# Reworked start-up of the encoder kernel: gain broadcast through the tensor engine, start-up loads spread over two DMA queues, and issue-order hints for the first norms, weight splits and table set-up

A Trainium2 kernel in Tile, reviewed for correctness before it was run.

## The reference

~~~python
import math
import jax, jax.numpy as jnp
from jax import lax
import numpy as np
D_MODEL = 1024
BATCH = 1
SEQ = 256
DEPTH = 1
DEC_BATCH = 1
DEC_SEQ = 512
PAST_LEN = 128
PLE_DIM = 256
N_ATTN_HEADS = 8
ATTN_HEAD_DIM = 64
ATTN_WIDTH = N_ATTN_HEADS * ATTN_HEAD_DIM
DILATED_PATTERNS = ((128, 1), (512, 4), (2048, 16))
REL_BUCKETS = 32
REL_MAX_DISTANCE = 1024
SSD_HEADS = 8
SSD_HEAD_DIM = 64
SSD_INNER = SSD_HEADS * SSD_HEAD_DIM
SSD_GROUPS = 2
SSD_STATE = 128
SSD_CONV = 5
SSD_CHUNK = 128
CONV_DIM = SSD_INNER + 2 * SSD_GROUPS * SSD_STATE
MIX_WIDTH = ATTN_WIDTH + SSD_INNER
IN_PROJ = 3 * ATTN_WIDTH + SSD_INNER + CONV_DIM + 2 * SSD_HEADS
PROJ_SPLITS = (ATTN_WIDTH, 2 * ATTN_WIDTH, 3 * ATTN_WIDTH, 3 * ATTN_WIDTH + SSD_INNER, 3 * ATTN_WIDTH + SSD_INNER + CONV_DIM)
N_EXPERTS = 16
EXPERT_FF = 2816
CAPACITY_FACTOR = 2
EPS = 1e-6
kernel_name = 'hybrid_dilated_ssd_expert_choice_encoder'
def _rmsnorm(x, g):
    xf = x.astype(jnp.float32)
    y = xf * lax.rsqrt(jnp.mean(xf * xf, axis=-1, keepdims=True) + EPS)
    return (y * g.astype(jnp.float32)).astype(x.dtype)
def _t5_bucket(rel):
    half = REL_BUCKETS // 2
    max_exact = half // 2
    n = np.abs(rel)
    large = max_exact + (np.log(np.maximum(n, 1) / max_exact) / math.log(REL_MAX_DISTANCE / max_exact) * (half - max_exact)).astype(np.int32)
    large = np.minimum(large, half - 1)
    return (np.where(rel > 0, half, 0) + np.where(n < max_exact, n, large)).astype(np.int32)
def _dilated_band_attention(q, k, v, rel_bias, window, dilation):
    b, s, h, e = q.shape
    half = window // (2 * dilation)
    blk = half
    n = s // dilation
    nb = -(-n // blk)
    npad = nb * blk
    def to_sub(a):
        a = a.reshape(b, n, dilation, h, e).transpose(0, 2, 1, 3, 4)
        return jnp.pad(a, ((0, 0), (0, 0), (0, npad - n), (0, 0), (0, 0)))
    def band(a):
        a = jnp.pad(to_sub(a), ((0, 0), (0, 0), (blk, blk), (0, 0), (0, 0))).reshape(b, dilation, nb + 2, blk, h, e)
        return jnp.concatenate([a[:, :, :-2], a[:, :, 1:-1], a[:, :, 2:]], axis=3)
    qb = to_sub(q).reshape(b, dilation, nb, blk, h, e)
    kb, vb = band(k), band(v)
    qi = np.arange(blk)[:, None]
    ki = np.arange(3 * blk)[None, :]
    off = ki - blk - qi
    u = np.arange(nb)[:, None, None] * blk - blk + ki[None]
    mask = (np.abs(off) <= half)[None] & (u >= 0) & (u < n)
    bias = rel_bias[_t5_bucket(off * dilation)].astype(jnp.float32).transpose(2, 0, 1)
    logits = jnp.einsum('bdnqhe,bdnkhe->bdnhqk', qb, kb) * (ATTN_HEAD_DIM ** -0.5) + bias
    logits = jnp.where(mask[:, None], logits, -jnp.inf)
    m = jnp.max(logits, axis=-1, keepdims=True)
    pexp = jnp.exp(logits - m)
    ssum = jnp.sum(pexp, axis=-1, keepdims=True)
    out = jnp.einsum('bdnhqk,bdnkhe->bdnqhe', pexp, vb) / ssum[..., 0].transpose(0, 1, 2, 4, 3)[..., None]
    lse = (m + jnp.log(ssum))[..., 0].transpose(0, 1, 2, 4, 3)
    out = out.reshape(b, dilation, npad, h, e)[:, :, :n].transpose(0, 2, 1, 3, 4).reshape(b, s, h, e)
    lse = lse.reshape(b, dilation, npad, h)[:, :, :n].transpose(0, 2, 1, 3).reshape(b, s, h)
    return out, lse
def _dilated_mixture(q, k, v, rel_bias):
    q, k, v = (a.astype(jnp.float32) for a in (q, k, v))
    outs, lses = [], []
    for window, dilation in DILATED_PATTERNS:
        o, l = _dilated_band_attention(q, k, v, rel_bias, window, dilation)
        outs.append(o)
        lses.append(l)
    w = jax.nn.softmax(jnp.stack(lses), axis=0)
    return jnp.sum(w[..., None] * jnp.stack(outs), axis=0)
def _ssd_scan(x, dt, A, bm, cm):
    b, s, h, p = x.shape
    g, n = bm.shape[2], bm.shape[3]
    r = h // g
    l = SSD_CHUNK
    c = s // l
    xdt = (x * dt[..., None]).reshape(b, c, l, g, r, p)
    a = (dt * A).reshape(b, c, l, g, r).transpose(0, 3, 4, 1, 2)
    a_cum = jnp.cumsum(a, axis=-1)
    bc = bm.reshape(b, c, l, g, n)
    cc = cm.reshape(b, c, l, g, n)
    seg = a_cum[..., :, None] - a_cum[..., None, :]
    tril = np.tril(np.ones((l, l), dtype=bool))
    decay = jnp.exp(jnp.where(tril, seg, -jnp.inf))
    cb = jnp.einsum('bclgn,bcsgn->bgcls', cc, bc)
    y_diag = jnp.einsum('bgcls,bgrcls,bcsgrp->bclgrp', cb, decay, xdt)
    decay_states = jnp.exp(a_cum[..., -1:] - a_cum)
    states = jnp.einsum('bclgn,bgrcl,bclgrp->bcgrpn', bc, decay_states, xdt)
    chunk_decay = jnp.exp(a_cum[..., -1])
    def step(hstate, inp):
        st, dec = inp
        return hstate * dec[..., None, None] + st, hstate
    h0 = jnp.zeros((b, g, r, p, n), jnp.float32)
    _, h_in = lax.scan(step, h0, (states.transpose(1, 0, 2, 3, 4, 5), chunk_decay.transpose(3, 0, 1, 2)))
    y_off = jnp.einsum('bclgn,cbgrpn,bgrcl->bclgrp', cc, h_in, jnp.exp(a_cum))
    return (y_diag + y_off).reshape(b, s, h, p)
def _ssd_mixer(z, xbc, dt_raw, conv_w, conv_b, dt_bias, a_log, d_skip, g_norm):
    b, s, _ = z.shape
    xbc = lax.conv_general_dilated(xbc, conv_w[:, None, :].astype(xbc.dtype), (1,), [(SSD_CONV // 2, SSD_CONV // 2)],
                                   dimension_numbers=('NWC', 'WIO', 'NWC'), feature_group_count=CONV_DIM)
    xbc = jax.nn.silu(xbc + conv_b.astype(xbc.dtype)).astype(jnp.float32)
    xs, bm, cm = jnp.split(xbc, [SSD_INNER, SSD_INNER + SSD_GROUPS * SSD_STATE], axis=-1)
    xs = xs.reshape(b, s, SSD_HEADS, SSD_HEAD_DIM)
    bm = bm.reshape(b, s, SSD_GROUPS, SSD_STATE)
    cm = cm.reshape(b, s, SSD_GROUPS, SSD_STATE)
    dt = jax.nn.softplus(dt_raw.astype(jnp.float32).reshape(b, s, 2, SSD_HEADS) + dt_bias.astype(jnp.float32))
    A = -jnp.exp(a_log.astype(jnp.float32))
    y_fwd = _ssd_scan(xs, dt[:, :, 0], A[0], bm, cm)
    flip = lambda a: a[:, ::-1]
    y_bwd = flip(_ssd_scan(flip(xs), flip(dt[:, :, 1]), A[1], flip(bm), flip(cm)))
    y = y_fwd + y_bwd + d_skip.astype(jnp.float32)[:, None] * xs
    y = y.reshape(b, s, SSD_INNER) * jax.nn.silu(z.astype(jnp.float32))
    yg = y.reshape(b, s, SSD_GROUPS, SSD_INNER // SSD_GROUPS)
    yg = yg * lax.rsqrt(jnp.mean(yg * yg, axis=-1, keepdims=True) + EPS)
    return (yg.reshape(b, s, SSD_INNER) * g_norm.astype(jnp.float32)).astype(z.dtype)
def _expert_choice_ffn(h, w_router, w_gate, w_up, w_down):
    t = h.shape[0]
    cap = max(1, CAPACITY_FACTOR * t // N_EXPERTS)
    aff = jax.nn.softmax((h @ w_router).astype(jnp.float32), axis=-1)
    gate, idx = lax.top_k(aff.T, cap)
    xs = h[idx]
    def expert(args):
        xe, wg, wu, wd = args
        return (jax.nn.silu(xe @ wg) * (xe @ wu)) @ wd
    ye = lax.map(expert, (xs, w_gate, w_up, w_down)) * gate[..., None].astype(h.dtype)
    return jnp.zeros_like(h).at[idx.reshape(-1)].add(ye.reshape(-1, h.shape[1]))
def _layer(x, pe, rel_bias, g_mix, w_in, conv_w, conv_b, dt_bias, a_log, d_skip, g_ssd, w_out,
           g_ffn, w_router, w_gate, w_up, w_down, g_pg, w_pg, w_ple, g_ple):
    b, s, _ = x.shape
    h = _rmsnorm(x, g_mix)
    proj = h @ w_in
    q, k, v, z, xbc, dt_raw = jnp.split(proj, PROJ_SPLITS, axis=-1)
    heads = lambda a: a.reshape(b, s, N_ATTN_HEADS, ATTN_HEAD_DIM)
    attn = _dilated_mixture(heads(q), heads(k), heads(v), rel_bias).reshape(b, s, ATTN_WIDTH).astype(x.dtype)
    ssd = _ssd_mixer(z, xbc, dt_raw, conv_w, conv_b, dt_bias, a_log, d_skip, g_ssd)
    x = x + jnp.concatenate([attn, ssd], axis=-1) @ w_out
    hn = _rmsnorm(x, g_ffn)
    x = x + _expert_choice_ffn(hn.reshape(b * s, D_MODEL), w_router, w_gate, w_up, w_down).reshape(b, s, D_MODEL)
    e = _rmsnorm(pe @ w_ple, g_ple)
    gate = jax.nn.sigmoid(_rmsnorm(x, g_pg) @ w_pg)
    return x + gate * e
def _trunk(x, p, rel_bias, g_mix, w_in, conv_w, conv_b, dt_bias, a_log, d_skip, g_ssd, w_out,
           g_ffn, w_router, w_gate, w_up, w_down, g_pg, w_pg, w_ple, g_ple, g_final):
    for i in range(DEPTH):
        x = _layer(x, p[i], rel_bias, g_mix[i], w_in[i], conv_w[i], conv_b[i], dt_bias[i], a_log[i], d_skip[i],
                   g_ssd[i], w_out[i], g_ffn[i], w_router[i], w_gate[i], w_up[i], w_down[i], g_pg[i], w_pg[i],
                   w_ple[i], g_ple[i])
    return _rmsnorm(x, g_final)
def setup_inputs(seed: int = 0) -> dict:
    key = jax.random.key(seed)
    ks = jax.random.split(key, 24)
    f32 = jnp.float32
    nrm = lambda k, shape, scale: jax.random.normal(k, shape, f32) * scale
    gain = lambda k, shape: 1.0 + 0.05 * jax.random.normal(k, shape, f32)
    dt0 = jnp.exp(jax.random.uniform(ks[10], (DEPTH, 2, SSD_HEADS), f32, math.log(1e-3), math.log(1e-1)))
    return {
        'x_prompt': nrm(ks[0], (BATCH, SEQ, D_MODEL), 1.0),
        'x_sample': nrm(ks[1], (DEC_BATCH, DEC_SEQ, D_MODEL), 1.0),
        'p_prompt': nrm(ks[2], (DEPTH, BATCH, SEQ, PLE_DIM), 1.0),
        'p_sample': nrm(ks[3], (DEPTH, DEC_BATCH, DEC_SEQ, PLE_DIM), 1.0),
        'rel_bias': nrm(ks[4], (REL_BUCKETS, N_ATTN_HEADS), 0.2),
        'g_mix': gain(ks[5], (DEPTH, D_MODEL)),
        'w_in': nrm(ks[6], (DEPTH, D_MODEL, IN_PROJ), D_MODEL ** -0.5),
        'conv_w': nrm(ks[7], (DEPTH, SSD_CONV, CONV_DIM), SSD_CONV ** -0.5),
        'conv_b': nrm(ks[8], (DEPTH, CONV_DIM), 0.02),
        'dt_bias': dt0 + jnp.log(-jnp.expm1(-dt0)),
        'a_log': jnp.log(jax.random.uniform(ks[9], (DEPTH, 2, SSD_HEADS), f32, 1.0, 16.0)),
        'd_skip': gain(ks[11], (DEPTH, SSD_HEADS)),
        'g_ssd': gain(ks[12], (DEPTH, SSD_INNER)),
        'w_out': nrm(ks[13], (DEPTH, MIX_WIDTH, D_MODEL), MIX_WIDTH ** -0.5),
        'g_ffn': gain(ks[14], (DEPTH, D_MODEL)),
        'w_router': nrm(ks[15], (DEPTH, D_MODEL, N_EXPERTS), D_MODEL ** -0.5),
        'w_gate': nrm(ks[16], (DEPTH, N_EXPERTS, D_MODEL, EXPERT_FF), D_MODEL ** -0.5),
        'w_up': nrm(ks[17], (DEPTH, N_EXPERTS, D_MODEL, EXPERT_FF), D_MODEL ** -0.5),
        'w_down': nrm(ks[18], (DEPTH, N_EXPERTS, EXPERT_FF, D_MODEL), EXPERT_FF ** -0.5),
        'g_pg': gain(ks[19], (DEPTH, D_MODEL)),
        'w_pg': nrm(ks[20], (DEPTH, D_MODEL, D_MODEL), D_MODEL ** -0.5),
        'w_ple': nrm(ks[21], (DEPTH, PLE_DIM, D_MODEL), PLE_DIM ** -0.5),
        'g_ple': gain(ks[22], (DEPTH, D_MODEL)),
        'g_final': gain(ks[23], (D_MODEL,)),
    }
def reference(x_prompt, x_sample, p_prompt, p_sample, rel_bias, g_mix, w_in, conv_w, conv_b, dt_bias, a_log,
              d_skip, g_ssd, w_out, g_ffn, w_router, w_gate, w_up, w_down, g_pg, w_pg, w_ple, g_ple, g_final):
    y_prompt = _trunk(x_prompt, p_prompt, rel_bias, g_mix, w_in, conv_w, conv_b, dt_bias, a_log, d_skip, g_ssd,
                      w_out, g_ffn, w_router, w_gate, w_up, w_down, g_pg, w_pg, w_ple, g_ple, g_final)
    y_sample = _trunk(x_sample, p_sample, rel_bias, g_mix, w_in, conv_w, conv_b, dt_bias, a_log, d_skip, g_ssd,
                      w_out, g_ffn, w_router, w_gate, w_up, w_down, g_pg, w_pg, w_ple, g_ple, g_final)
    return (y_prompt, y_sample)
_drawn_inputs = setup_inputs
def setup_inputs(seed=0):
    import zlib
    import numpy as np
    out = dict(_drawn_inputs(seed))
    spreads = {}
    factors = {'rel_bias': 3.078, 'd_skip': 2.88, 'g_pg': 7.25, 'g_ple': 2.845, 'conv_b': 3.048}
    for name, (base, spread) in spreads.items():
        noise = np.random.default_rng([zlib.crc32(name.encode()), seed]).standard_normal(out[name].shape)
        drawn = base * np.exp(spread * noise) if base else spread * noise
        out[name] = __import__('jax').numpy.asarray(drawn.astype(out[name].dtype))
    for name, factor in factors.items():
        out[name] = (out[name] * factor).astype(out[name].dtype)
    return out
~~~

## The kernel before

This version passed the check below.

Parts that the change does not touch are left out, as marked.

~~~python
import math
from contextlib import ExitStack
import numpy as np
import concourse.bass as bass
import concourse.tile as tile
from concourse import mybir
from concourse._compat import with_exitstack
F32 = mybir.dt.float32
BF16 = mybir.dt.bfloat16
F32R = mybir.dt.float32r
I32 = mybir.dt.int32
U32 = mybir.dt.uint32
AF = mybir.ActivationFunctionType
ALU = mybir.AluOpType
AX = mybir.AxisListType
PSUM = bass.MemoryType.PSUM
DRAM = bass.MemoryType.DRAM
P = 128
D = 1024
KD = D // P
NT = 6
T = NT * P
GROUPS = ((2, 4), (0, 2))
H = 8
HD = 64
W = 512
FF = 2816
NE = 16
CAPS = (64, 32)
NB = 3
FR = FF // 2
FC = FR // 4
DC = D // 4
KF = FR // P
PLE = 256
EPS = 1e-6
TD = 511
NEG = -1.0e30
# ... lines 39 to 43 left out
class Stream:
    def __init__(self, nc, items):
        self.nc, self.items = nc, items
        self.free_raw, self.free_pairs, self.raw, self.hl = [], [], {}, {}
        self.n_dma = self.n_split = self.n_use = 0
        self.retired, self.joining = None, (None, [])
    def add(self, pool, n_raw, n_pairs=0):
        self.free_raw += [(pool, f"r{i}") for i in range(n_raw)]
        self.free_pairs += [((pool, f"h{i}"), (pool, f"l{i}")) for i in range(n_pairs)]
        self.pump()
    def join(self, pool):
        self.joining = pool, []
    def retire(self, pool):
        self.free_raw = [s for s in self.free_raw if s[0] is not pool]
        self.retired = pool
    def tile(self, slot, i, dtype):
        k, n = self.items[i][1:]
        t = slot[0].tile([P, 2048], dtype, tag=slot[1], bufs=1, name="ws")
        return t[:, :k * n].rearrange("p (k n) -> p k n", k=k)
    def pump(self):
        while self.free_raw and self.n_dma < len(self.items):
            s = self.free_raw.pop(0)
            t = self.tile(s, self.n_dma, F32)
            self.nc.sync.dma_start(t, self.items[self.n_dma][0])
            self.raw[self.n_dma] = t, s
            self.n_dma += 1
    def split(self):
        i = self.n_split
        if i >= self.n_dma or not self.free_pairs:
            return False
        pair = self.free_pairs.pop(0)
        hi, lo = (self.tile(s, i, F32R) for s in pair)
        raw, s = self.raw.pop(i)
        self.nc.scalar.activation(hi, raw, AF.Copy)
        self.nc.vector.tensor_tensor(lo, raw, hi, op=ALU.subtract)
        self.hl[i] = (hi, lo), pair
        self.n_split += 1
        if s[0] is self.joining[0]:
            self.joining[1].append(s)
            if len(self.joining[1]) == 2:
                self.free_pairs.append(tuple(self.joining[1]))
                self.joining = None, []
        elif s[0] is not self.retired:
            self.free_raw.append(s)
        self.pump()
        return True
    def ahead(self, n):
        while self.n_split < self.n_use + n and self.split():
            pass
# ... lines 93 to 100 left out
class Feed:
    SLOT = FR
# ... lines 103 to 109 left out
    def tile(self, slot, n, dtype=F32):
        return slot[0].tile([P, self.SLOT], dtype, tag=slot[1], bufs=1, name="wf")[:, :n]
    def pump(self):
        while self.slots and self.n_dma < len(self.items):
            slot = self.slots.pop(0)
            src = self.items[self.n_dma]
            t = self.tile(slot, src.shape[-1])
            self.nc.sync.dma_start(t, src)
            self.held[self.n_dma] = t, slot
            self.n_dma += 1
# ... lines 120 to 125 left out
    def take(self, n, dtype=F32):
        return self.tile(self.slots.pop(0), n, dtype)
@with_exitstack
def block_kernel(ctx, tc, x_prompt, x_sample, p_prompt, p_sample, rel_bias, g_mix, w_in, conv_w, conv_b, dt_bias,
# ... lines 130 to 132 left out
    S, Q = Group(0), Group(1)
    def rows(prompt, sample, t):
        return prompt[t * P:(t + 1) * P, :] if t < 2 else sample[(t - 2) * P:(t - 1) * P, :]
    x_rows = lambda t: rows(x_prompt[0], x_sample[0], t)
    p_rows = lambda t: rows(p_prompt[0, 0], p_sample[0, 0], t)
    N_B, N_C, N_D, PLE_A = 8, 11, 6, 4
    y_rows = lambda t: rows(y_prompt[0], y_sample[0], t)
    def row_bcast(v, n):
        return bass.AP(tensor=v.tensor, offset=v.offset, ap=[[0, P], [1, n]])
    def pool(name, side):
        return tc.alloc_tile_pool(name=name, bufs=1, side=side, reuse_waits="tile")
    def cols(w, c0, n):
        return w[:, c0:c0 + n].rearrange("(k p) c -> p k c", p=P), w.shape[0] // P, n
    def halves(w, c0, n):
        k = 2048 // n
        return [cols(w[r:r + k * P, :], c0, n) for r in range(0, w.shape[0], k * P)]
    proj_xbc = [cols(w_in[0], 2048 + 256 * c, 256) for c in range(4)]
    proj_xbc.insert(1, cols(w_in[0], 3072, 16))
# ... lines 151 to 154 left out
    items.append((w_ple[0].rearrange("(k p) c -> p k c", p=P), 2, D))
    ws = Stream(nc, items)
    def ups(e, r):
        return [w[0, e, P * k:P * (k + 1), FR * r:FR * (r + 1)] for k in range(KD) for w in (w_gate, w_up)]
    def downs(e, r):
        return [w_down[0, e, FR * r + P * k:FR * r + P * (k + 1), :] for k in range(KF)]
# ... lines 161 to 163 left out
    for e in range(NE):
        for r in range(2):
            order += ups(e, r) + (downs(e - 1 + r, 1 - r) if e + r else [])
    order += downs(NE - 1, 1) + [w_pg[0][k * P:(k + 1) * P, :] for k in range(KD)]
    wf = Feed(nc, order)
    cpool = pool("consts", "left")
# ... lines 170 to 172 left out
    dram = ctx.enter_context(tc.tile_pool(name="dram", bufs=1, space=DRAM))
    psum = ctx.enter_context(tc.tile_pool(name="psum", bufs=1, space=PSUM))
    def bank(tag, bufs):
        return psum.tile([P, 512], F32, tag=tag, bufs=bufs, name=tag)
    pA = lambda: bank("pA", 2)
    pB = lambda: bank("pB", 3)
    pT = lambda: bank("pT", 2)
    pO = lambda: bank("pO", 1)
    masks = cpool.tile([P, 6, P], F32, name="masks")
    ident, u_le, u_ge, m_gt, m_lt, ones = (masks[:, i, :] for i in range(6))
    mhalf = cpool.tile([P, 2], F32, name="mhalf")
    rowc = cpool.tile([P, 19], F32, name="rowc")
    feat = cpool.tile([P, 48], F32, name="feat")
    dtb = cpool.tile([P, 2 * H], F32, name="dtb")
    a_neg = cpool.tile([P, 2 * H], F32, name="a_neg")
    dsk = cpool.tile([P, H], F32, name="dsk")
    wr = cpool.tile([P, KD, NE], F32, name="wr")
    gates = cpool.tile([P, NB, NE], F32, name="gates")
    quart = cpool.tile([P, NB, NE], I32, name="quart")
    tbl = dram.tile([H, 1024], F32, name="tbl")
    tbl_rep = dram.tile([H, P, 1024], F32, name="tbl_rep")
    for g in (S, Q):
        g.hn_d, g.acc_d = (dram.tile([4 * g.n, DC], F32, name=f"{x}{g.i}") for x in ("hn_d", "acc_d"))
        g.hn_rows, g.acc_rows = (x.rearrange("(t j) c -> t (j c)", j=4) for x in (g.hn_d, g.acc_d))
    def mm3(out, st, mv, first, last):
        (sh, sl), (mh, ml) = st, mv
        nc.tensor.matmul(out, lhsT=sh, rhs=mh, start=first, stop=False)
        nc.tensor.matmul(out, lhsT=sh, rhs=ml, start=False, stop=False)
        nc.tensor.matmul(out, lhsT=sl, rhs=mh, start=False, stop=last)
    def rstd_of(p, ss, n, width):
        r = p.tile([P, n], F32, tag="rstd", bufs=3, name="rstd")
        nc.vector.tensor_scalar(r, ss, 1.0 / width, EPS, op0=ALU.mult, op1=ALU.add)
        nc.gpsimd.tensor_tensor(r, r, mhalf[:, :n], op=ALU.pow)
        return r
    def sumsq(p, src, scr):
        ss = p.tile([P, 1], F32, tag="ss", bufs=3, name="ss")
        nc.scalar.activation(scr, src, AF.Square, accum_out=ss)
        return ss
    def transposes(src, k0, k, n=P, bank=None):
        p = (bank or pT)()
        for j in range(k):
            nc.tensor.transpose(p[:, j * n:(j + 1) * n], src[:, (k0 + j) * P:(k0 + j + 1) * P], ident[:n, :n])
        return p[:, :k * n].rearrange("p (j q) -> p j q", j=k)
    def split_to(hi, lo, src):
        nc.scalar.activation(hi, src, AF.Copy)
        nc.vector.tensor_tensor(lo, src, hi, op=ALU.subtract)
    def heads(ap):
        return ap.rearrange("p (h e) -> p h e", e=HD)
    def bc(ap, n):
        return ap.unsqueeze(2).to_broadcast([ap.shape[0], ap.shape[1], n])
    pending, later = [], []
# ... lines 224 to 231 left out
    def drive(dense, side, per, keep=3):
        due = 0.0
        for unit, evac in dense:
            flush()
            due += per
            while due >= 1.0:
                due -= 1.0
                next(side, None)
            unit()
            pending.append(evac)
            ws.ahead(keep)
    def chain(*gens):
        for gn in gens:
            yield from gn
    def beside(*gens):
        gens = list(gens)
        while gens:
            for gn in gens[:]:
                if next(gn, gens) is gens:
                    gens.remove(gn)
            yield
    def norm(x, gm, scr):
        r = rstd_of(cpool, sumsq(cpool, x, scr), 1, D)
        nc.vector.scalar_tensor_tensor(x, x, r, gm, op0=ALU.mult, op1=ALU.mult)
    def turn_in(g, t, xn, k0):
        h_ap, l_ap = g.hT(k0, slice(t * P, (t + 1) * P))
        split_to(h_ap, l_ap, transposes(xn, k0, 4))
    def feat_units(g, m_list, evac):
        st, tok = {}, slice(0, g.n)
        for u, (m, n) in enumerate(m_list):
            res = {}
            def unit(u=u, m=m, n=n, res=res):
                if u == 0:
                    st["i"], st["w"] = ws.get()
                wh, wl = st["w"]
                res["o"] = o = pA()[:n, :g.n]
                for k in range(KD):
                    mm3(o, (wh[:, k, m:m + n], wl[:, k, m:m + n]), g.hk(k, tok), k == 0, k == KD - 1)
                if u == len(m_list) - 1:
                    ws.free(st["i"])
            yield unit, lambda res=res, m=m: evac(m, res["o"])
    def tok_units(g, evac):
        st = {}
        for t in range(g.nt):
            res = {}
            def unit(t=t, res=res):
                if t == 0:
                    st["i"], st["w"] = ws.get()
                wh, wl = st["w"]
                res["o"] = o = pA()[:, :256]
                for k in range(KD):
                    mm3(o, g.hk(k, slice(t * P, (t + 1) * P)), (wh[:, k, :], wl[:, k, :]), k == 0, k == KD - 1)
                if t == g.nt - 1:
                    ws.free(st["i"])
            yield unit, lambda res=res, t=t: evac(t, res["o"])
    two = [(0, P), (P, P)]
    def units_xbc(g, late):
        def conv_evac(m, o, c):
            mt = 2 * c + m // P
            xp = g.xp[mt % 2]
            nc.scalar.activation(xp[:, 2:2 + g.n], o, AF.Copy)
            dst = g.xsT[:, mt, :] if mt < 4 else g.bcT[:, mt - 4, :]
            n = g.n
            nc.scalar.activation(dst, xp[:, 0:n], AF.Identity, scale=feat[:, mt:mt + 1], bias=feat[:, 40 + mt:41 + mt])
            for j in range(1, 5):
                nc.vector.scalar_tensor_tensor(dst, xp[:, j:j + n], feat[:, 8 * j + mt:8 * j + mt + 1], dst,
                                               op0=ALU.mult, op1=ALU.add)
            return None if late else lambda: nc.scalar.activation(dst, dst, AF.Silu) and None
        def dt_evac(m, o):
            raw = g.dtraw
            nc.scalar.activation(raw, o, AF.Copy)
            def rest():
                p = pT()
                for j in range(g.nt):
                    nc.tensor.transpose(p[:, j * 16:(j + 1) * 16], raw[:, j * P:(j + 1) * P], ident[:16, :16])
                nc.vector.tensor_tensor(g.dtr, p[:, :g.nt * 16].rearrange("p (j h) -> p j h", h=16),
                                        dtb.unsqueeze(1).to_broadcast([P, g.nt, 16]), op=ALU.add)
                g.dt_known = True
            return rest
        for b in range(2):
            nc.gpsimd.memset(g.xp[b][:, 0:2], 0.0)
            nc.gpsimd.memset(g.xp[b][:, g.n + 2:g.n + 4], 0.0)
        for c in range(4):
            yield from feat_units(g, two, lambda m, o, c=c: conv_evac(m, o, c))
            if c == 0:
                yield from feat_units(g, [(0, 16)], dt_evac)
    def units_z(g, func):
        for c in range(2):
            yield from tok_units(g, lambda t, o, c=c: (nc.scalar.activation(
                g.zs[:, t, c * 256:(c + 1) * 256], o, func), None)[1])
    def units_q(g):
        for c in range(2):
            yield from feat_units(g, two, lambda m, o, c=c: (nc.vector.tensor_scalar(
                g.qT[:, 2 * c + m // P, :], o, HD ** -0.5, None, op0=ALU.mult), None)[1])
    def units_k(g):
        for c in range(2):
            yield from feat_units(g, two, lambda m, o, c=c: (nc.scalar.activation(
                g.kT[:, 2 * c + m // P, :], o, AF.Copy), None)[1])
    def units_v(g):
        for c in range(2):
            yield from tok_units(g, lambda t, o, c=c: (nc.scalar.activation(
                g.v[:, t, c * 256:(c + 1) * 256], o, AF.Copy), None)[1])
    def steps_of_dt(g, q2):
        nt = g.nt
        u, s, s2, g.dtv, g.acl = (q2.tile([P, nt, 2 * H], F32, name=f"dt{i}") for i in range(5))
        while not g.dt_known:
            yield
        nc.scalar.activation(u, g.dtr, AF.Abs)
        nc.scalar.activation(u, u, AF.Exp, scale=-1.0)
        yield
        nc.vector.tensor_scalar(s, u, 2.0, None, op0=ALU.add)
        nc.vector.reciprocal(s, s)
        nc.vector.tensor_tensor(s, s, u, op=ALU.mult)
        nc.vector.tensor_tensor(s2, s, s, op=ALU.mult)
        nc.vector.tensor_scalar(u, s2, 1.0 / 17.0, None, op0=ALU.mult)
        yield
        for k in (15, 13, 11, 9, 7, 5, 3):
# ... lines 349 to 352 left out
        yield
        nc.vector.tensor_scalar(g.dtr, g.dtr, 0.0, None, op0=ALU.max)
        nc.vector.scalar_tensor_tensor(g.dtv, u, 2.0, g.dtr, op0=ALU.mult, op1=ALU.add)
        nc.vector.tensor_tensor(g.acl, g.dtv, a_neg.unsqueeze(1).to_broadcast([P, nt, 2 * H]), op=ALU.mult)
    def ssd(g, q2):
        nt, n = g.nt, g.n
        tk = lambda t: slice(t * P, (t + 1) * P)
        dtv, acl = g.dtv, g.acl
        ddt = q2.tile([P, nt, 2 * H], F32, name="ddt")
        ad = q2.tile([P, 2, nt, 4, 32], F32, tag="ad", bufs=1, name="ad")
        gs = q2.tile([P, W], F32, name="gs")
        bt = q2.tile([P, nt, 2, P], F32, tag="bt", bufs=1, name="bt")
        nc.sync.dma_start(gs, row_bcast(g_ssd[0], W))
        nc.gpsimd.memset(ad, 0.0)
        def turn(t):
            p = pT()
            for j in range(4):
                nc.tensor.transpose(p[:, j * P:(j + 1) * P], g.xsT[:, j, tk(t)], ident)
            p2 = pT()
            for j in range(2):
                nc.tensor.transpose(p2[:, j * P:(j + 1) * P], g.bcT[:, j, tk(t)], ident)
            nc.scalar.activation(g.xs[:, t, :], p, AF.Copy)
            nc.vector.tensor_copy(bt[:, t], p2[:, :256].rearrange("p (g n) -> p g n", g=2))
        for t in range(nt):
            turn(t)
            if t == 0:
                for d in range(2):
                    src = acl[:, :, d * H:(d + 1) * H].unsqueeze(2).to_broadcast([P, nt, 2, H])
                    nc.vector.tensor_copy(ad[:, d, :, :2, d * H:(d + 1) * H], src)
                    nc.vector.tensor_scalar(ad[:, d, :, :2, 16 + d * H:16 + (d + 1) * H], src, -1.0, None, op0=ALU.mult)
            yield
        p = pB()
        pe = p[:, :3 * nt * 16].rearrange("p (w t h) -> p w t h", w=3, t=nt)
        sums = q2.tile([P, 3, nt, 2 * H], F32, name="sums")
        for w, d, m in ((0, 0, u_le), (0, 1, u_ge), (1, 0, m_gt), (1, 1, m_lt), (2, 0, ones), (2, 1, ones)):
            nc.tensor.matmul(pe[:, w, :, d * H:(d + 1) * H], lhsT=m, rhs=acl[:, :, d * H:(d + 1) * H],
                             start=True, stop=True)
        pc = pB()
        for t in range(nt):
            for d, m in ((0, u_le), (1, u_ge)):
                nc.tensor.matmul(pc[:, tk(t)], lhsT=ad[:, d, t].rearrange("p a b -> p (a b)"), rhs=m,
                                 start=d == 0, stop=d == 1)
        nc.scalar.activation(sums, pe, AF.Exp)
        ea, cd = sums[:, 0], sums[:, 2]
        nc.vector.tensor_tensor(ddt, sums[:, 1], dtv, op=ALU.mult)
        vv = q2.tile([P, n], F32R, name="vv")
        xm = q2.tile([P, n], F32, tag="ad", bufs=1, name="xmv")
# ... lines 400 to 404 left out
        def decayed(step):
            out = []
            for d in range(2):
                t = step if d == 0 else nt - 1 - step
                xd = q2.tile([P, W], F32, tag="y", bufs=2, name="xd")
# ... lines 410 to 414 left out
        def decays(t, k):
            out = []
            for d in range(2):
                r = q2.tile([P, 4, P], F32R, tag="rt", bufs=4 if nt > 2 else 2, name="rt")
# ... lines 419 to 426 left out
        for step in range(nt - 1):
            new = []
            for d, t, xd in ready:
# ... lines 430 to 433 left out
                h = q2.tile([P, W], F32, tag="hst", bufs=2 * (nt - 1), name="hst")
# ... lines 435 to 448 left out
        def gram(t):
# ... lines 450 to 453 left out
            gt = q2.tile([P, 2, 2, P], F32, tag="gt", bufs=2, name="gt")
# ... lines 455 to 460 left out
        for j in range(2 * nt + 4):
# ... lines 462 to 488 left out
            if t < nt:
                nt_, nk = divmod(j + 1, 2)
                e = q2.tile([P, 4, P], F32, tag="e", bufs=3 if nt > 2 else 2, name="e")
                ef = e.rearrange("p h s -> p (h s)")
                w = q2.tile([P, 4, P], F32, tag="w", bufs=3 if nt > 2 else 2, name="w")
# ... lines 494 to 496 left out
                w2 = q2.tile([P, 4, P], F32, tag="w2", bufs=2, name="w2")
# ... lines 498 to 505 left out
            if k == 0 and 0 <= tp_ < nt:
                y = q2.tile([P, W], F32, tag="y", bufs=2, name="y")
                tmp = q2.tile([P, nt * 256], F32, tag="bt", bufs=1, name="ytmp")[:, :W]
# ... lines 509 to 515 left out
            if k == 1 and 0 <= tp_ < nt:
                y = ys[tp_]
                tmp = q2.tile([P, nt * 256], F32, tag="bt", bufs=1, name="ytmp")[:, :W]
                ss = q2.tile([P, 2], F32, tag="ss2", bufs=2, name="ss2")
# ... lines 520 to 528 left out
    def attn(g, q2, look):
# ... lines 530 to 533 left out
        def stack(i, j):
            own, other = ((lo_, hi_), (hi_, lo_))[j]
            qs = q2.tile([P, n], F32R, tag="qs", bufs=depth, name="qs")
            k1 = q2.tile([P, n], F32R, tag="k1", bufs=depth, name="k1")
            k2 = q2.tile([P, n], F32R, tag="k2", bufs=depth, name="k2")
            ql = q2.tile([P, n], F32R, tag="ql", bufs=1, name="ql")
            s = q2.tile([P, wid], F32, tag="sk", bufs=depth, name="sk")
# ... lines 541 to 557 left out
        for s in range(len(slots) + 3):
# ... lines 559 to 584 left out
            if pl:
                lgs[s] = []
                for j in range(2):
                    lg = g.lg[s % 3][:, j, :]
                    st = q2.tile([P, 4], F32, tag="st", bufs=10, name="st")
# ... lines 590 to 601 left out
            if 0 <= s - 3 < len(slots):
                for j, st in enumerate(st_of[s - 3]):
                    h, c = 2 * ia + j, ta * P + j * HD
                    nc.vector.reciprocal(st[:, 3:4], st[:, 2:3])
                    nc.vector.tensor_scalar(g.om[ta][:, h * HD:(h + 1) * HD], po[:, c:c + HD], st[:, 3:4], None,
                                            op0=ALU.mult)
            if s < len(slots) and i + look < 4 and t < 2:
                stack(i + look, t)
            yield
    def units_out(part, order, mp):
        wo, tiles = {}, {}
        def prep(g, t):
            if (g.i, t) not in tiles:
                src = g.xsT[:, :, t * P:(t + 1) * P] if part else transposes(g.om[t], 0, 4)
                tiles[g.i, t] = [mp.tile([P, 4, P], F32R, tag="m" + x, bufs=2, name="m" + x) for x in "hl"]
                split_to(*tiles[g.i, t], src)
        prep(*order[0][:2])
        for u, (g, t, c) in enumerate(order):
            res = {}
            def unit(g=g, t=t, c=c, u=u, res=res):
                prep(g, t)
                if c not in wo:
                    wo[c] = ws.get()
                mh, ml = tiles[g.i, t]
                wh, wl = wo[c][1]
                res["p"] = p = pA()
                for k in range(4):
                    mm3(p, (mh[:, k, :], ml[:, k, :]), (wh[:, k, :], wl[:, k, :]), k == 0, k == 3)
                if all(x[2] != c for x in order[u + 1:]):
                    ws.free(wo[c][0])
                for x in order[u + 1:u + 3]:
                    if (x[0].i, x[1]) not in tiles:
# ... lines 634 to 643 left out
    def router(g, t, xm):
        row = slice(t * P, (t + 1) * P)
        hn = fin.tile([P, D], F32, tag="hn", bufs=2, name="hn")
        r = rstd_of(wk, sumsq(wk, xm, hn), 1, D)
        xT = fin.tile([P, KD, P], F32, tag="xT", bufs=2, name="xT")
        nc.sync.dma_start(g.acc_rows[row, :], xm)
        for k0 in (0, 4):
            src = transposes(xm, k0, 4)
            nc.scalar.activation(xT[:, k0:k0 + 4, :], src, AF.Copy)
        nc.gpsimd.tensor_tensor(hn.rearrange("p (j k c) -> p j k c", j=4, c=32), by_tile(xm), by_tile(gff), op=ALU.mult)
        nc.scalar.activation(hn, hn, AF.Copy, scale=r)
        nc.sync.dma_start(g.hn_rows[row, :], hn)
        yield
        pr = pB()
        for k in range(KD):
            nc.tensor.matmul(pr[:, :NE], lhsT=xT[:, k, :], rhs=wr[:, k, :], start=k == 0, stop=k == KD - 1)
        st = wk.tile([P, 4], F32, tag="st3", bufs=2, name="st3")
        af = wk.tile([P, NE], F32, tag="af", bufs=2, name="af")
        nc.vector.tensor_reduce(st[:, 0:1], pr[:, :NE], axis=AX.X, op=ALU.max)
        nc.vector.tensor_scalar(st[:, 1:2], st[:, 0:1], r, -1.0, op0=ALU.mult, op1=ALU.mult)
        nc.scalar.activation(af, pr[:, :NE], AF.Exp, bias=st[:, 1:2], scale=r, accum_out=st[:, 2:3])
        nc.vector.reciprocal(st[:, 3:4], st[:, 2:3])
        nc.vector.tensor_scalar(af, af, st[:, 3:4], None, op0=ALU.mult)
        yield
        p = pO()
        nc.tensor.transpose(p[:NE, :P], af, ident)
        nc.vector.tensor_copy(affs[0][g.row:g.row + NE, t * P:(t + 1) * P], p[:NE, :P])
        g.routed += 1
        yield
    def routers():
        while True:
            if to_route:
                yield from to_route.pop(0)
            else:
                yield
# ... lines 679 to 686 left out
    def ple_turn():
        pes = [pw.tile([P, PLE], F32, name=f"pe{t}") for t in range(NT)]
        for t in PLE_ORDER:
            nc.sync.dma_start(pes[t], p_rows(t))
        yield
        for t in PLE_ORDER:
            pts[t] = [pw.tile([P, 2, P], F32R, name=f"pe{x}{t}") for x in "hl"]
            split_to(*pts[t], transposes(pes[t], 0, 2))
            yield
    def ple():
        wi, wp = ws.get()
        for t in PLE_ORDER:
            evs[t] = ev = xms.tile([P, D], F32, tag=f"x{t}", bufs=1, name="ev")
            for c in range(2):
                s_ = slice(c * 512, (c + 1) * 512)
                p = pA()
                for k in range(2):
                    mm3(p, (pts[t][0][:, k, :], pts[t][1][:, k, :]), (wp[0][:, k, s_], wp[1][:, k, s_]),
                        k == 0, k == 1)
                nc.scalar.activation(ev[:, s_], p, AF.Copy)
                yield
        ws.free(wi)
    def ple_norm(t):
        ev = evs[t]
        with tc.issue_after(turned[-1].ins):
            ev_norm(ev)
    def ev_norm(ev):
        r = rstd_of(wk, sumsq(wk, ev, wk.tile([P, D], BF16, tag="a0", bufs=1, name="scr")), 1, D)
        nc.vector.scalar_tensor_tensor(ev, ev, r, gpl, op0=ALU.mult, op1=ALU.mult)
    for g, x in ((S, ""), (Q, "q")):
        g.xsT = mxs.tile([P, 4, g.n], F32, name="xsT" + x)
    Q.om = [mxa.tile([P, W], F32, name=f"omq{t}") for t in range(Q.nt)]
# ... lines 719 to 722 left out
    qtmp = pool("qtmp", "left")
    tp = pool("setup", "left")
    ht = [hts.tile([P, KD, S.n], F32R, name=f"h{i}") for i in range(2)]
    hq = [hqs.tile([P, KD, Q.n], F32R, name=f"hq{i}") for i in range(2)]
    for g, h in ((S, ht), (Q, hq)):
        g.hk = lambda k, tok, h=h: (h[0][:, k, tok], h[1][:, k, tok])
        g.hT = lambda k0, tok, h=h: (h[0][:, k0:k0 + 4, tok], h[1][:, k0:k0 + 4, tok])
        g.dt_known, g.routed = False, 0
    Q.qT = qkvq.tile([P, 4, Q.n], F32, name="qTq")
    Q.kT = qkvq.tile([P, 4, Q.n], F32, name="kTq")
    Q.v = qkvq.tile([P, Q.nt, W], F32, name="vq")
    Q.bcT = qtmp.tile([P, 4, Q.n], F32, name="bcTq")
    Q.zs = qtmp.tile([P, Q.nt, W], F32, name="zsq")
    Q.dtr = qtmp.tile([P, Q.nt, 2 * H], F32, name="dtrq")
    Q.xp = [qtmp.tile([P, Q.n + 4], F32, name=f"xpq{b}") for b in range(2)]
    Q.dtraw = qtmp.tile([16, Q.n], F32, name="dtrawq")
    gm = nrm.tile([P, D], F32, name="gm")
    def load_x(t):
        xt = nrm.tile([P, D], F32, tag="xt", bufs=2, name="xt")
        nc.sync.dma_start(xt, x_rows(t))
        return xt
    def norm_x(xt):
        norm(xt, gm, nrm.tile([P, D], F32, tag="scr", bufs=1, name="scr"))
    mview = c_masks.rearrange("p (m s) -> p m s", m=6)
    xq = [load_x(Q.t0)]
    nc.sync.dma_start(ident, mview[:, 0, :])
    nc.gpsimd.dma_start(gm, row_bcast(g_mix[0], D))
    xq.append(load_x(Q.t0 + 1))
    ws.add(w_a, 2, 2)
    nc.sync.dma_start(masks[:, 1:, :], mview[:, 1:, :])
    nc.vector.memset(mhalf, -0.5)
    warm = tp.tile([P, 2], F32, name="warm")
    nc.scalar.activation(warm, mhalf, AF.Square)
    def setup():
        fr = tp.tile([48, P], F32, name="fr")
        gf = tp.tile([KD, P], F32, name="gf")
        relb = tp.tile([33, H], F32, name="relb")
        ctab = tp.tile([33, 2 * TD + 1], F32, name="ctab")
        tb = tp.tile([H, 1024], F32, name="tb")
        nc.sync.dma_start(fr[:40, :], conv_w[0].rearrange("j (m p) -> (j m) p", p=P))
        nc.sync.dma_start(fr[40:48, :], conv_b[0].rearrange("(m p) -> m p", p=P))
        nc.sync.dma_start(dtb, row_bcast(dt_bias[0].rearrange("a h -> (a h)"), 2 * H))
        nc.sync.dma_start(a_neg, row_bcast(a_log[0].rearrange("a h -> (a h)"), 2 * H))
        yield
        p = pT()
        nc.tensor.transpose(p[:, :48], fr, ident[:48, :48])
        nc.vector.tensor_copy(feat, p[:, :48])
        nc.sync.dma_start(dsk, row_bcast(d_skip[0], H))
        nc.sync.dma_start(rowc, c_rows)
        nc.sync.dma_start(wr, w_router[0].rearrange("(k p) e -> p k e", p=P))
        nc.sync.dma_start(gf, g_ffn[0].rearrange("(k p) -> k p", p=P))
        nc.vector.memset(relb[32:33, :], 1.0)
        nc.sync.dma_start(relb[:32, :], rel_bias)
        nc.sync.dma_start(ctab, c_table)
        nc.vector.memset(tb, 0.0)
        yield
        p = pT()
        nc.tensor.transpose(p[:, :KD], gf, ident[:KD, :KD])
        nc.vector.tensor_tensor(wr, wr, bc(p[:, :KD], NE), op=ALU.mult)
        nc.scalar.activation(a_neg, a_neg, AF.Exp)
        nc.vector.tensor_scalar(a_neg, a_neg, -1.0, None, op0=ALU.mult)
        for c0, n in ((0, 512), (512, 511)):
            p = pB()
            nc.tensor.matmul(p[:H, :n], lhsT=relb, rhs=ctab[:, c0:c0 + n], start=True, stop=True)
            nc.vector.tensor_copy(tb[:, c0:c0 + n], p[:H, :n])
        nc.sync.dma_start(tbl, tb)
        yield
    def skews():
        for h in range(H):
            nc.sync.dma_start(tbl_rep[h], tbl[h:h + 1, :].to_broadcast([P, 1024]))
            yield
    def norm_s():
        for t in range(S.nt):
            xt = load_x(S.t0 + t)
            yield
            norm_x(xt)
            yield
            turn_in(S, t, xt, 0)
            turn_in(S, t, xt, 4)
            yield
    prep = setup()
    next(prep)
    for t in range(2):
        norm_x(xq[t])
        turn_in(Q, t, xq[t], 0)
        turn_in(Q, t, xq[t], 4)
    ws.ahead(1)
    next(prep)
    drive(units_xbc(Q, False), beside(prep, steps_of_dt(Q, qtmp)), 1)
    tp.release()
    x_s = norm_s()
    drive(units_z(Q, AF.Silu), beside(skews(), x_s), 2)
    p2 = pool("ssdq", "left")
    Q.xs = p2.tile([P, Q.nt, W], F32, name="xsq")
# ... lines 817 to 829 left out
    S.qT = skv.tile([P, 4, S.n], F32, name="qT")
    S.kT = skv.tile([P, 4, S.n], F32, name="kT")
    S.v = skv.tile([P, S.nt, W], F32, name="v")
    S.bcT = sbc.tile([P, 4, S.n], F32, name="bcT")
    S.dtr = sbc.tile([P, S.nt, 2 * H], F32, name="dtr")
    S.xp = [xps.tile([P, S.n + 4], F32, name=f"xp{b}") for b in range(2)]
    S.dtraw = xps.tile([16, S.n], F32, name="dtraw")
    p2 = pool("attq", "right")
    Q.lg = [p2.tile([P, 2, Q.n], F32, name=f"lgq{i}") for i in range(3)]
    Q.pt = p2.tile([P, 4, Q.n], F32, name="ptq")
    side = beside(attn(Q, p2, 2), steps_of_dt(S, sbc))
    drive(units_xbc(S, True), side, 1.25)
    for _ in side:
        flush()
# ... lines 844 to 852 left out
    S.zs = sst.tile([P, S.nt, W], F32, name="zs")
    S.xs = sst.tile([P, S.nt, W], F32, name="xs")
# ... lines 855 to 865 left out
    ROUNDS = CAPS[S.i] // 8
    FIRST_Q = ROUNDS - CAPS[Q.i] // 8
    S.row, Q.row = 0, 32
    affs = [wk.tile([32 + NE, S.n], F32, tag=f"a{i}", bufs=1, name="aff") for i in range(2)]
    vals = wk.tile([32 + NE, CAPS[S.i]], F32, name="vals")
    idx_u = wk.tile([32 + NE, CAPS[S.i]], U32, name="idxu")
    for a in affs:
        nc.gpsimd.memset(a, -1.0)
    xms = pool("xms", "right")
    for g in (S, Q):
        g.xm = [xms.tile([P, D], F32, tag=f"x{g.t0 + t}", bufs=1, name="xm") for t in range(g.nt)]
        for t in range(g.nt):
            nc.sync.dma_start(g.xm[t], x_rows(g.t0 + t))
    oms = pool("oms", "right")
    om = [oms.tile([P, 2, W], F32, tag=f"o{t}", bufs=1, name="om") for t in range(2)]
    S.om = [om[t // 2][:, t % 2] for t in range(S.nt)]
    at = pool("atts", "right")
    S.lg = [at.tile([P, 2, S.n], F32, name=f"lg{i}") for i in range(3)]
    S.pt = at.tile([P, 4, S.n], F32, name="pt")
# ... lines 885 to 895 left out
    gff = fin.tile([P, D], F32, name="gff")
    nc.sync.dma_start(gff, row_bcast(g_ffn[0], D))
    w_b = pool("w_b", "right")
    pw = pool("ple", "right")
    PLE_ORDER = (2, 3, 4, 5, 0, 1)
    ws.add(pw, 0, 1)
    turns = ple_turn()
    next(turns)
# ... lines 904 to 927 left out
    sq, tq = slice(32, 32 + NE), slice(8 * FIRST_Q, 8 * ROUNDS)
    p, p_q = pO(), pB()
    for u, x in enumerate((idx_u, vals)):
        reps = wk.tile([32 + NE, NB, 4, 32], F32, tag="reps", bufs=2, name="reps")
# ... lines 932 to 935 left out
        for b in range(2):
            nc.tensor.transpose(p[:, 32 * u + NE * b:32 * u + NE * (b + 1)], flat[:NE, b], ident[:NE, :NE])
        nc.tensor.transpose(p_q[:, NE * u:NE * (u + 1)], flat[sq, 2], ident[sq, sq])
        for y, src in ((slice(0, 2), p[:, 32 * u:32 * u + 32].rearrange("p (b e) -> p b e", b=2)),
                       (2, p_q[:, NE * u:NE * (u + 1)])):
            if u:
                nc.vector.tensor_copy(gates[:, y], src)
            else:
                nc.vector.tensor_scalar(quart[:, y], src, 4.0, rowc[:, 18:19], op0=ALU.mult, op1=ALU.add)
    for _ in emb:
        pass
# ... lines 947 to 952 left out
    def gather(e):
        xgs[e] = [exw.tile([P, DC], F32, tag=f"xg{b}", bufs=1, name="xg") for b in range(NB)]
# ... lines 955 to 957 left out
    def turn_x(e):
        xts[e] = [exw.tile([P, DC], F32, tag=f"x{b}", bufs=2, name="xe") for b in range(NB)]
# ... lines 960 to 966 left out
    turn_x(0)
    def blocks(out, st, k, w, first, last, which=range(NB)):
        for b in which:
            for j in range(4):
                nc.tensor.matmul(out[b][32 * j:32 * j + 32], lhsT=st[b][:, 32 * k:32 * k + 32], rhs=w[:, j],
                                 start=first[b], stop=last, skip_group_check=True)
    def up(e, r):
# ... lines 974 to 979 left out
        hts_[e, r] = [exw.tile([P, FR // 4], F32, tag=f"h{b}", bufs=2, name="ht") for b in range(NB)]
        for b in range(NB):
            sg = wk.tile([P, FC], F32, tag=f"a{b % 2}", bufs=1, name="sg")
            hv = exw.tile([P, FC], F32, tag="hv", bufs=2, name="hv")
# ... lines 984 to 1014 left out
    def emit(e, which):
        for b in which:
            ye = exw.tile([P, DC], F32, tag=f"ye{b}", bufs=1, name="ye")
# ... lines 1018 to 1028 left out
    gpl, gfi = (oms.tile([P, D], F32, tag=f"o{i}", bufs=1, name="g") for i in range(2))
# ... lines 1030 to 1042 left out
    gpg = oms.tile([P, D], F32, tag="o0", bufs=1, name="gpg")
# ... lines 1044 to 1052 left out
    def tail_prep(t):
        g = Q if t < 2 else S
        row = slice((t - g.t0) * P, (t - g.t0 + 1) * P)
        xt = wf.tile(keep[t % 2][0], D)
        nc.sync.dma_start(xt, g.acc_rows[row, :])
        xg = q5.tile([P, D], F32, tag="xg5", bufs=1, name="xg5")
        nc.vector.tensor_tensor(xg, xt, gpg, op=ALU.mult)
        xh, xl = (q5.tile([P, KD, P], F32R, tag="x" + t_, bufs=2, name="x5") for t_ in "hl")
        for k0 in (0, 4):
            split_to(xh[:, k0:k0 + 4, :], xl[:, k0:k0 + 4, :], transposes(xg, k0, 4))
        r = rstd_of(wk, sumsq(wk, xt, q5.tile([P, D], BF16, tag="scr5", bufs=1, name="scr5")), 1, D)
        xs5[t] = xt, evs[t], xh, xl, r
    tail_prep(0)
    for t in range(NT):
# ... lines 1067 to 1069 left out
        sg = wf.tile(keep[t % 2][1], D)
# ... lines 1071 to 1078 left out
        r = rstd_of(wk, sumsq(wk, sg, q5.tile([P, D], BF16, tag="scr5", bufs=1, name="scr5")), 1, D)
# ... lines 1080 to 1111 left out
_INS = ['x_prompt', 'x_sample', 'p_prompt', 'p_sample', 'rel_bias', 'g_mix', 'w_in', 'conv_w', 'conv_b', 'dt_bias',
        'a_log', 'd_skip', 'g_ssd', 'w_out', 'g_ffn', 'w_router', 'w_gate', 'w_up', 'w_down', 'g_pg', 'w_pg', 'w_ple',
        'g_ple', 'g_final']
_OUTS = [((1, 256, 1024), 'float32'), ((1, 512, 1024), 'float32')]
def kernel(**inputs):
# ... lines 1117 to 1122 left out
    for name, a in given:
        arrays[f"in_{name}"] = a
        args.append(nc.dram_tensor(f"in_{name}", a.shape, mybir.dt.from_np(a.dtype), kind="ExternalInput").ap())
    for i, (shape, dtype) in enumerate(_OUTS):
        args.append(nc.dram_tensor(f"out_{i}", shape, mybir.dt.from_np(np.dtype(dtype)), kind="ExternalOutput").ap())
# ... lines 1128 to 1132 left out
~~~

## The change

The change shortens the time before the first projection matmuls. The `g_mix` gain row arrives as one 4 KiB row and is spread over the partitions by a matmul against a row of ones, replacing a broadcast DMA, and the identity and convolution rows load from the ScalarE queue beside the activations on the sync queue. `issue_after` hints keep ScalarE and TensorE on the critical norm, split and matmul chain. The remaining set-up work, such as the router gain, `a_neg` and the bias table, is deferred by a few units, and one more weight block is split ahead.

~~~diff
--- before.py
+++ after.py
@@ -1,6 +1,6 @@
 import math
-from contextlib import ExitStack
+from contextlib import ExitStack, nullcontext
 import numpy as np
 import concourse.bass as bass
 import concourse.tile as tile
 from concourse import mybir
@@ -46,8 +46,9 @@
         self.nc, self.items = nc, items
         self.free_raw, self.free_pairs, self.raw, self.hl = [], [], {}, {}
         self.n_dma = self.n_split = self.n_use = 0
         self.retired, self.joining = None, (None, [])
+        self.within = nullcontext
     def add(self, pool, n_raw, n_pairs=0):
         self.free_raw += [(pool, f"r{i}") for i in range(n_raw)]
         self.free_pairs += [((pool, f"h{i}"), (pool, f"l{i}")) for i in range(n_pairs)]
         self.pump()
@@ -73,9 +74,10 @@
             return False
         pair = self.free_pairs.pop(0)
         hi, lo = (self.tile(s, i, F32R) for s in pair)
         raw, s = self.raw.pop(i)
-        self.nc.scalar.activation(hi, raw, AF.Copy)
+        with self.within():
+            self.nc.scalar.activation(hi, raw, AF.Copy)
         self.nc.vector.tensor_tensor(lo, raw, hi, op=ALU.subtract)
         self.hl[i] = (hi, lo), pair
         self.n_split += 1
         if s[0] is self.joining[0]:
@@ -193,29 +195,30 @@
     tbl_rep = dram.tile([H, P, 1024], F32, name="tbl_rep")
     for g in (S, Q):
         g.hn_d, g.acc_d = (dram.tile([4 * g.n, DC], F32, name=f"{x}{g.i}") for x in ("hn_d", "acc_d"))
         g.hn_rows, g.acc_rows = (x.rearrange("(t j) c -> t (j c)", j=4) for x in (g.hn_d, g.acc_d))
+    latest, squares, halves_ = [], [], []
     def mm3(out, st, mv, first, last):
         (sh, sl), (mh, ml) = st, mv
         nc.tensor.matmul(out, lhsT=sh, rhs=mh, start=first, stop=False)
         nc.tensor.matmul(out, lhsT=sh, rhs=ml, start=False, stop=False)
-        nc.tensor.matmul(out, lhsT=sl, rhs=mh, start=False, stop=last)
+        latest[:] = [nc.tensor.matmul(out, lhsT=sl, rhs=mh, start=False, stop=last)]
     def rstd_of(p, ss, n, width):
         r = p.tile([P, n], F32, tag="rstd", bufs=3, name="rstd")
         nc.vector.tensor_scalar(r, ss, 1.0 / width, EPS, op0=ALU.mult, op1=ALU.add)
         nc.gpsimd.tensor_tensor(r, r, mhalf[:, :n], op=ALU.pow)
         return r
     def sumsq(p, src, scr):
         ss = p.tile([P, 1], F32, tag="ss", bufs=3, name="ss")
-        nc.scalar.activation(scr, src, AF.Square, accum_out=ss)
+        squares[:] = [nc.scalar.activation(scr, src, AF.Square, accum_out=ss)]
         return ss
     def transposes(src, k0, k, n=P, bank=None):
         p = (bank or pT)()
         for j in range(k):
             nc.tensor.transpose(p[:, j * n:(j + 1) * n], src[:, (k0 + j) * P:(k0 + j + 1) * P], ident[:n, :n])
         return p[:, :k * n].rearrange("p (j q) -> p j q", j=k)
     def split_to(hi, lo, src):
-        nc.scalar.activation(hi, src, AF.Copy)
+        halves_[:] = [nc.scalar.activation(hi, src, AF.Copy)]
         nc.vector.tensor_tensor(lo, src, hi, op=ALU.subtract)
     def heads(ap):
         return ap.rearrange("p (h e) -> p h e", e=HD)
     def bc(ap, n):
@@ -252,11 +255,11 @@
             yield
     def norm(x, gm, scr):
         r = rstd_of(cpool, sumsq(cpool, x, scr), 1, D)
         nc.vector.scalar_tensor_tensor(x, x, r, gm, op0=ALU.mult, op1=ALU.mult)
-    def turn_in(g, t, xn, k0):
+    def turn_in(g, t, xn, k0, bank=None):
         h_ap, l_ap = g.hT(k0, slice(t * P, (t + 1) * P))
-        split_to(h_ap, l_ap, transposes(xn, k0, 4))
+        split_to(h_ap, l_ap, transposes(xn, k0, 4, bank=bank))
     def feat_units(g, m_list, evac):
         st, tok = {}, slice(0, g.n)
         for u, (m, n) in enumerate(m_list):
             res = {}
@@ -743,27 +746,34 @@
         return xt
     def norm_x(xt):
         norm(xt, gm, nrm.tile([P, D], F32, tag="scr", bufs=1, name="scr"))
     mview = c_masks.rearrange("p (m s) -> p m s", m=6)
+    g_row = tp.tile([1, D], F32, name="g_row")
+    one_row = tp.tile([1, P], F32, name="one_row")
+    nc.scalar.dma_start(g_row, g_mix)
     xq = [load_x(Q.t0)]
-    nc.sync.dma_start(ident, mview[:, 0, :])
-    nc.gpsimd.dma_start(gm, row_bcast(g_mix[0], D))
+    nc.scalar.dma_start(ident, mview[:, 0, :])
+    fr = tp.tile([48, P], F32, name="fr")
+    nc.scalar.dma_start(fr[:40, :], conv_w[0].rearrange("j (m p) -> (j m) p", p=P))
+    nc.scalar.dma_start(fr[40:48, :], conv_b[0].rearrange("(m p) -> m p", p=P))
     xq.append(load_x(Q.t0 + 1))
     ws.add(w_a, 2, 2)
-    nc.sync.dma_start(masks[:, 1:, :], mview[:, 1:, :])
     nc.vector.memset(mhalf, -0.5)
+    nc.vector.memset(one_row, 1.0)
     warm = tp.tile([P, 2], F32, name="warm")
     nc.scalar.activation(warm, mhalf, AF.Square)
+    for c in range(2):
+        p = pB()
+        nc.tensor.matmul(p, lhsT=one_row, rhs=g_row[:, c * 512:(c + 1) * 512], start=True, stop=True)
+        gm_set = nc.scalar.activation(gm[:, c * 512:(c + 1) * 512], p, AF.Copy)
     def setup():
-        fr = tp.tile([48, P], F32, name="fr")
         gf = tp.tile([KD, P], F32, name="gf")
         relb = tp.tile([33, H], F32, name="relb")
         ctab = tp.tile([33, 2 * TD + 1], F32, name="ctab")
         tb = tp.tile([H, 1024], F32, name="tb")
-        nc.sync.dma_start(fr[:40, :], conv_w[0].rearrange("j (m p) -> (j m) p", p=P))
-        nc.sync.dma_start(fr[40:48, :], conv_b[0].rearrange("(m p) -> m p", p=P))
         nc.sync.dma_start(dtb, row_bcast(dt_bias[0].rearrange("a h -> (a h)"), 2 * H))
         nc.sync.dma_start(a_neg, row_bcast(a_log[0].rearrange("a h -> (a h)"), 2 * H))
+        nc.sync.dma_start(masks[:, 1:, :], mview[:, 1:, :])
         yield
         p = pT()
         nc.tensor.transpose(p[:, :48], fr, ident[:48, :48])
         nc.vector.tensor_copy(feat, p[:, :48])
@@ -774,17 +784,21 @@
         nc.vector.memset(relb[32:33, :], 1.0)
         nc.sync.dma_start(relb[:32, :], rel_bias)
         nc.sync.dma_start(ctab, c_table)
         nc.vector.memset(tb, 0.0)
-        yield
+        for _ in range(4):
+            yield
         p = pT()
-        nc.tensor.transpose(p[:, :KD], gf, ident[:KD, :KD])
+        with tc.issue_after(latest[0].ins):
+            nc.tensor.transpose(p[:, :KD], gf, ident[:KD, :KD])
         nc.vector.tensor_tensor(wr, wr, bc(p[:, :KD], NE), op=ALU.mult)
-        nc.scalar.activation(a_neg, a_neg, AF.Exp)
+        with tc.issue_after(halves_[0].ins):
+            nc.scalar.activation(a_neg, a_neg, AF.Exp)
         nc.vector.tensor_scalar(a_neg, a_neg, -1.0, None, op0=ALU.mult)
         for c0, n in ((0, 512), (512, 511)):
             p = pB()
-            nc.tensor.matmul(p[:H, :n], lhsT=relb, rhs=ctab[:, c0:c0 + n], start=True, stop=True)
+            with tc.issue_after(latest[0].ins):
+                nc.tensor.matmul(p[:H, :n], lhsT=relb, rhs=ctab[:, c0:c0 + n], start=True, stop=True)
             nc.vector.tensor_copy(tb[:, c0:c0 + n], p[:H, :n])
         nc.sync.dma_start(tbl, tb)
         yield
     def skews():
@@ -802,12 +816,16 @@
             yield
     prep = setup()
     next(prep)
     for t in range(2):
-        norm_x(xq[t])
-        turn_in(Q, t, xq[t], 0)
-        turn_in(Q, t, xq[t], 4)
-    ws.ahead(1)
+        with tc.issue_after(gm_set.ins):
+            norm_x(xq[t])
+        turn_in(Q, t, xq[t], 0, (pT, pB)[t])
+        turn_in(Q, t, xq[t], 4, (pT, pB)[t])
+    second = squares[0].ins
+    ws.within = lambda: tc.issue_after(second)
+    ws.ahead(2)
+    ws.within = nullcontext
     next(prep)
     drive(units_xbc(Q, False), beside(prep, steps_of_dt(Q, qtmp)), 1)
     tp.release()
     x_s = norm_s()
~~~

## The check

The check is the build for the chip, then a run in the instruction-level simulator with its race detector on. The run must end, and the outputs must be finite and agree with the reference within bounds. The ways it can end:

A. it passes
B. a data race: two accesses to the same memory (SBUF, PSUM or DRAM) that nothing orders, a PSUM bank conflict among them
C. a semaphore race: a wait that different increments can meet, or an increment or clear that is not ordered with a wait and can change what the wait sees
D. deadlock or hang: instructions wait on each other for ever, whether the build finds the cycle, the simulator stops, or the run times out
E. NaN or inf turns up in an output or on the way
F. wrong values: finite, but they differ from the reference by more than the check allows
G. a read of memory that was never written or still holds another tile's data, or an access out of bounds
H. the build refuses the kernel: no space, an operand or instruction that the hardware rules do not allow, or a check of the builder such as low-precision accumulation
I. the chip stops the program with an error

## The review, before the run

**Order of generated work.** This is the place that deserves the least trust. `setup()` now yields four times where it yielded once, so the `a_neg` exponential and negation, the `wr` scaling and the `tbl` store are traced later. Any reader of `a_neg` or `wr` traced before them would silently use raw values.

- `units_xbc(Q, False)` has 2 + 1 + 6 = 9 units, so `drive` with `per` 1 calls `next(side)` nine times.
- The second `next(prep)` stops at the first of the four yields. Side calls 1 to 3 consume the other three, call 4 runs the tail, and call 5 ends the generator.
- `steps_of_dt` waits on `g.dt_known`, which is set by the `rest` closure of the third unit. That unit is evacuated no earlier than the flush before call 4.
- From there it has at least three yields before `nc.vector.tensor_tensor(g.acl, ..., a_neg...)`, so that read comes at call 7 or later. `beside` also steps `prep` first.
- `a_neg` is therefore negated in trace order before its first reader. `steps_of_dt` begins no later than before, so the nine calls still suffice.
- `tp.release()` follows call 9, and `skews()` reads `tbl` after that. The deferred tail is complete by then.

**Closure state.**
- `latest` is filled by units 0 to 2 before call 4 reads `latest[0].ins`.
- `halves_` is filled by the two `turn_in` pairs.
- `squares[0]` is the second norm's Square when `second` is taken.
- `self.within()` yields either a fresh `nullcontext` or a fresh `issue_after`. It is reset before `drive`.

**Deadlock.** Every new edge points to an instruction already traced on the same engine.
- `second` needs `xq[1]`, `gm_set` and the `scr` slot, and none of these depends on a weight split.
- The `gf` transpose waits for the dt unit's last matmul. That matmul needs only banks and splits traced earlier.
- `ws.ahead(2)` uses exactly the two pairs from `ws.add(w_a, 2, 2)`. Both accessors of each raw tile are traced before `pump` refills that slot.

**PSUM.**
- Banks remain 2 + 3 + 2 + 1 = 8.
- The `pB` first writes come in this order: two gain halves, two transposes groups for t = 1, then two bias-table matmuls. Each tile's readers are traced immediately, so three slots cycle without a held bank.
- Each gain matmul writes 512 fp32 columns, exactly one bank, which is the limit on the Trainium skill's PSUM page. Each is a single `start=True, stop=True` group.
- In `split_to` the VectorE subtract reads `hi`, so it waits for the ScalarE read of the same bank.

**Gain broadcast.**
- `one_row` is memset whole, and `g_row` is filled whole from the `[1, 1024]` `g_mix`.
- K = 1 gives `out[p, c] = 1.0 * g[c]`, with shapes `[1,128]` and `[1,512]`. Both operands are fp32, so there is no rounding to F32R.
- Both halves of `gm` are written before `norm` reads it, and that is a tracked dependency. The `issue_after(gm_set.ins)` edge affects only the Square, which does not read `gm`.

**Loads.**
- `ident` and `masks[:, 1:, :]` are disjoint parts of one tile on two queues.
- The masks other than `ident` are first read in `ssd`, well after the moved load.
- The two `fr` loads cover partitions 0–39 and 40–47, and the transpose reads 48.
- Plain copies without a cast may be issued from ScalarE as HWDGE, per the Trainium skill's DMA page. Tile supplies the semaphores.

**Space.** `tp` grows by 4 KiB plus 512 B, to about 14 KiB. It is released before `ssdq` takes the same place on the left, with no pool visibly dropped between. `ssdq` holds several 2 KiB double-buffered tags and is larger, so the peak should not rise.

**Hint versus synchronisation.** None of the hinted instructions has a data dependency on its anchor. The NoSync edges replace no needed wait.

**Numerics.** Multiplying by one leaves the gain unchanged, so routing choices should not shift.

Chances: A 87%, B 2%, C 1%, D 3%, E 1%, F 2%, G 1%, H 3%, I 0%.

Forecast: A

## The result

The version passed the check. It also gave the right result on a Trainium2 chip.

## Which parts matter

Each of these was run through the same check:

- the change without its part at lines 201 to 209 (from `nc.tensor.matmul(out, lhsT=sl, rhs=mh, start=False, stop=last)`) of the kernel before: was refused by the build ("IndexError: list index out of range /   line 1147, in kernel: block_kernel(tc, *args) /   line 824, in block_kernel: second = squares[0].ins")
- the change without its part at lines 778 to 809 (from `yield`) of the kernel before: passed the check

## Why

Most of the change moves or hints work. Only the gain broadcast makes a value in a new way. The full version passed the check and gave the right result on the chip, so the riskiest places hold.

**The deferred tail of `setup()`.** The second `next(prep)` stops at the first of the four yields in `for _ in range(4):`. In `drive`, `next(side, None)` runs before `unit()`, so side calls 1 to 3 use up the other yields and call 4 runs the tail. By then three units are traced, so `latest[0]` exists, and it is the last matmul of the dt unit.

- The first reader of the final `a_neg` is the `g.acl` product in `steps_of_dt`. It lies at least three yields past `while not g.dt_known`, so it comes at call 7 or later.
- `beside` also steps `prep` first.
- The loop makes nine calls, so the store `nc.sync.dma_start(tbl, tb)` is traced before `skews()` reads `tbl`.

Two slips show how narrow this is; neither was run. With the old single `yield` and the hints kept, the tail would run before the first unit and find `latest` empty. With `range(10)`, the nine calls would end before the tail, and `tbl` would never be written.

**The anchors.** `latest`, `squares` and `halves_` must hold instructions before they are indexed. The run without lines 201 to 209 shows this for `squares`: the build stopped with `IndexError: list index out of range` at `second = squares[0].ins`. The lists themselves still existed there, but nothing filled `squares`.

**Hints against real dependencies.** `with tc.issue_after(gm_set.ins):` puts its edge on the ScalarE Square, which never reads `gm`. The reader of `gm` is VectorE's `scalar_tensor_tensor(x, x, r, gm, ...)`. It is ordered by the tracked write of `gm` by the two Copy activations.

The run without lines 778 to 809 dropped this hint, the other hints, the delay, the `pB` banks and the second early split, and it still passed. The gain matmul and the moved loads therefore need none of them to pass this check.

**The gain itself.** `lhsT=one_row` is `[1,128]` and each half of `g_row` is `[1,512]`. Every output is one product with 1.0, and each half fills one bank. Leaving out `nc.vector.memset(one_row, 1.0)` would have left `one_row` never written (not run).

**Banks.** `turn_in` for the second row tile takes `pB` after the two gain halves. With three slots its second group must take a slot that an earlier `pB` tile held, and the readers of those tiles, the Copies into `gm` and the split of the first group, are already traced. Nothing holds a bank while it waits for another.

**Early splits.** `ws.ahead(2)` takes the two pairs that `ws.add(w_a, 2, 2)` provides. The edge to `second` cannot close a cycle, because that Square needs its row load, `gm_set` through the hint, and the scratch slot, none of which waits for a split.

**Moved loads.** No traced instruction between the old and the new place of the `masks[:, 1:, :]` load reads those masks.

The evidence does not settle three things:

- whether each hint was useful, since lines 778 to 809 were left out only as a block;
- whether the start-up became shorter, since no time is shown;
- whether the broadcast gain is equal bit for bit, since the check allows bounds.

## On a chip

The version gave the right result on a chip, but nothing shown tells how often it was run. The Trainium skill's PSUM page says that two engines meeting on one bank and quadrant raise an error and can return wrong data. For the newly used `pB` banks the safety rests on the ordering argued from the code.

## The review in hindsight

The forecast was right. The step that decided it was counting calls: the tail runs at side call 4, after three units, while the `a_neg` reader comes at call 7 or later and the loop makes nine calls. That closed the empty-`latest`, stale-`a_neg` and missing-`tbl` suspicions together.

The remark that "The NoSync edges replace no needed wait" was borne out for the part at lines 778 to 809, since the kernel passed without it. The check that `squares[0]` is filled in time matches the build error seen when its recording was removed.

There is one small gap. "Multiplying by one leaves the gain unchanged" was stated from the arithmetic of a product with one, with nothing shown about how the tensor engine treats fp32 operands. The passing runs show it is close enough, not that it is exact.

## What to carry to other kernels

When a change delays part of a generator, count the `next` calls: the delayed part must come after the instructions it names as anchors and before its first reader, and the driving loop must make enough calls to reach it. When an ordering hint takes its anchor from a list, find the line that fills the list and check that it is traced first; here its absence stopped the build. Ask of each hint whether the kernel would still be ordered without it; here the run without the hinted block passed, so in this check the tracked dependencies were enough.
